# A change to a kernel

A Trainium2 kernel in Tile for eight cores. Each change is traced through the code before it is run; then its result is given, and at the end why.

## The inputs

From the reference program:

~~~python
D_MODEL = 1024
BATCH = 1
SEQ = 1024
DEPTH = 1
DEC_BATCH = 1
DEC_SEQ = 512
PAST_LEN = 128
D_FF = 2816
N_HEADS_A = 8
N_KV_A = 2
HEAD_DIM_A = 64
GROUP_A = N_HEADS_A // N_KV_A
WINDOW = 128
BLOCK = 128
N_HEADS_B = 8
Q_LORA = 256
KV_LORA = 128
NOPE_B = 64
ROPE_B = 32
QK_DIM_B = NOPE_B + ROPE_B
V_DIM_B = 64
ROPE_THETA = 10000.0
EPS = 1e-6
A_Q = N_HEADS_A * HEAD_DIM_A
A_KV = N_KV_A * HEAD_DIM_A
IN_WIDTH = A_Q + 2 * A_KV + Q_LORA + KV_LORA + ROPE_B
MIX_WIDTH = N_HEADS_A * HEAD_DIM_A + N_HEADS_B * V_DIM_B
N_MOD = 9
kernel_name = "hymba_swa_mla_macaron_adaln_encoder"
_drawn_inputs = setup_float32
def setup_float32(seed: int = 0) -> dict:
    key = jax.random.key(0)
    ks = jax.random.split(key, 32)
    f32 = jnp.float32
    def nrm(k, shape, std):
        return jax.random.normal(k, shape, f32) * std
    def gain(k, dim):
        return 1.0 + 0.02 * jax.random.normal(k, (DEPTH, dim), f32)
    L = DEPTH
    return {
        "x_prompt": nrm(ks[0], (BATCH, SEQ, D_MODEL), 1.0),
        "x_sample": nrm(ks[1], (DEC_BATCH, DEC_SEQ, D_MODEL), 1.0),
        "c_prompt": nrm(ks[2], (BATCH, D_MODEL), 1.0),
        "c_sample": nrm(ks[3], (DEC_BATCH, D_MODEL), 1.0),
        "ada_w": nrm(ks[4], (L, D_MODEL, N_MOD * D_MODEL), D_MODEL ** -0.5),
        "ada_b": nrm(ks[5], (L, N_MOD * D_MODEL), 0.02),
        "ffn1_norm": gain(ks[6], D_MODEL),
        "ffn1_wg": nrm(ks[7], (L, D_MODEL, D_FF), D_MODEL ** -0.5),
        "ffn1_wu": nrm(ks[8], (L, D_MODEL, D_FF), D_MODEL ** -0.5),
        "ffn1_wd": nrm(ks[9], (L, D_FF, D_MODEL), D_FF ** -0.5),
        "mix_norm": gain(ks[10], D_MODEL),
        "w_in": nrm(ks[11], (L, D_MODEL, IN_WIDTH), D_MODEL ** -0.5),
        "swa_q_norm": gain(ks[12], HEAD_DIM_A),
        "swa_k_norm": gain(ks[13], HEAD_DIM_A),
        "swa_sink": nrm(ks[14], (L, N_HEADS_A), 0.5),
        "mla_q_lora_norm": gain(ks[15], Q_LORA),
        "mla_w_uq": nrm(ks[16], (L, Q_LORA, N_HEADS_B * QK_DIM_B), Q_LORA ** -0.5),
        "mla_kv_lora_norm": gain(ks[17], KV_LORA),
        "mla_w_ukv": nrm(ks[18], (L, KV_LORA, N_HEADS_B * (NOPE_B + V_DIM_B)), KV_LORA ** -0.5),
        "mla_q_norm": gain(ks[19], QK_DIM_B),
        "mla_k_norm": gain(ks[20], QK_DIM_B),
        "w_out": nrm(ks[21], (L, MIX_WIDTH, D_MODEL), MIX_WIDTH ** -0.5),
        "ffn2_norm": gain(ks[22], D_MODEL),
        "ffn2_wg": nrm(ks[23], (L, D_MODEL, D_FF), D_MODEL ** -0.5),
        "ffn2_wu": nrm(ks[24], (L, D_MODEL, D_FF), D_MODEL ** -0.5),
        "ffn2_wd": nrm(ks[25], (L, D_FF, D_MODEL), D_FF ** -0.5),
        "final_norm": gain(ks[26], D_MODEL),
    }
def setup_float32(seed=0):
    import zlib
    import numpy as np
    out = dict(_drawn_inputs(seed))
    spreads = {}
    factors = {'ffn1_norm': 6.682,
     'mix_norm': 8.0,
     'swa_q_norm': 8.0,
     'swa_k_norm': 8.0,
     'swa_sink': 8.0,
     'mla_q_lora_norm': 8.0,
     'mla_kv_lora_norm': 8.0,
     'mla_q_norm': 8.0,
     'mla_k_norm': 8.0,
     'ffn2_norm': 7.522,
     'final_norm': 2.823}
    for name, (base, spread) in spreads.items():
        noise = np.random.default_rng([zlib.crc32(name.encode()), seed]).standard_normal(out[name].shape)
        drawn = base * np.exp(spread * noise) if base else spread * noise
        out[name] = __import__('jax').numpy.asarray(drawn.astype(out[name].dtype))
    for name, factor in factors.items():
        out[name] = (out[name] * factor).astype(out[name].dtype)
    return out
def setup_inputs():
    return {k: jnp.asarray(v).astype(jnp.bfloat16) for k, v in setup_float32(0).items()}
~~~

## The kernel

This version passes the check below. Parts that the changes do not touch are left out, as marked.

~~~python
from contextlib import ExitStack
import numpy as np
import ml_dtypes
from concourse import mybir
import concourse.bass as bass
BF = mybir.dt.bfloat16
F32 = mybir.dt.float32
H = mybir.dt.float16
AF = mybir.ActivationFunctionType
OP = mybir.AluOpType
AX = mybir.AxisListType
SET_LE = "natural_log_exp_and_others"
SET_SI = "silu_and_others"
EPS = 1e-6
AMP = 16.0
def input_shard_spec():
    m = ("core_a", "core_b", "hbm")
    return {"x_prompt": (None, m, None), "x_sample": (None, m, None)}
def _const_tables():
    eye = np.eye(128)
    def rot(n, d):
        r = np.zeros((128, 128))
        for b in range(n):
            for i in range(d // 2):
                r[b * d + i + d // 2, b * d + i] = -1
                r[b * d + i, b * d + i + d // 2] = 1
        return r
    bo = np.kron(np.eye(2), np.ones((64, 64)))
    bo32 = np.kron(np.eye(4), np.ones((32, 32)))
    eh = np.zeros((128, 224))
    eh[:, 96:128] = 1
    sel = np.zeros((128, 4, 96))
    pl = np.zeros((128, 4, 96))
    for h in range(4):
        sel[32 * h, h, :] = 1
        for i in range(32):
            pl[32 * h + i, h, 64 + i] = 1
    cst = np.concatenate([eye, rot(2, 64), rot(4, 32), bo, np.ones((128, 128)),
                          sel.reshape(128, 384), pl.reshape(128, 384), bo32, eh], axis=1).astype(np.float16)
    trig = np.zeros((8, 128, 4, 192))
    mask = np.full((8, 128, 704), -1e30)
    for p in range(8):
        pos = np.concatenate([p * 128 + np.arange(128), p * 64 + np.arange(64)])
        i1 = 10000.0 ** (-np.arange(0, 64, 2) / 64)
        i2 = 10000.0 ** (-np.arange(0, 32, 2) / 32)
        a1 = i1[np.arange(128) % 32][:, None] * pos[None]
        a2 = i2[np.arange(128) % 16][:, None] * pos[None]
        trig[p] = np.stack([np.cos(a1), np.sin(a1), np.cos(a2), np.sin(a2)], axis=1)
        q = p * 128 + np.arange(128)[:, None]
        k = (p - 1) * 128 + np.arange(384)[None]
        mask[p, :, 0:384][(np.abs(q - k) <= 128) & (k >= 0) & (k < 1024)] = 0
        q = p * 64 + (np.arange(128) % 64)[:, None]
        k = (p - 2) * 64 + np.arange(320)[None]
        mask[p, :, 384:704][(np.abs(q - k) <= 128) & (k >= 0) & (k < 512)] = 0
    return cst, trig.astype(np.float16).reshape(8, 128, 768), mask.astype(ml_dtypes.bfloat16)
def kernel(tc, ins, outs):
    nc = tc.nc
    ALL = [list(range(8))]
    cst_np, trig_np, mask_np = _const_tables()
    cst_d = nc.inline_tensor(cst_np, name="cst_t")
    trig_d = nc.inline_tensor(trig_np, name="trig_t")
    mask_d = nc.inline_tensor(mask_np, name="mask_t")
    W = {k: ins[k][0] for k in ("ada_w", "ffn1_wg", "ffn1_wu", "ffn1_wd", "w_in", "mla_w_uq", "mla_w_ukv",
                                "w_out", "ffn2_wg", "ffn2_wu", "ffn2_wd")}
    with tc.sbuf_pool(name="one", bufs=1) as pool, \
            tc.sbuf_pool(name="wf", bufs=3) as wpool, \
            tc.sbuf_pool(name="act", bufs=2) as apool:
        PS = {}
        stk = {}
        def psum_phase(nb, nsm):
            if "s" in stk:
                stk.pop("s").close()
            if nb + nsm == 0:
                return
            es = ExitStack()
            PS["sm"] = es.enter_context(tc.psum_pool(name="psm", bufs=nsm, reuse_waits="tile"))
            if nb:
                PS["big"] = es.enter_context(tc.psum_pool(name="pb", bufs=nb, reuse_waits="tile"))
            stk["s"] = es
        psum_phase(2, 4)
        def big(dtype=F32):
            return PS["big"].tile([128, 1024], F32, name="big", tag="big")
        def small():
            return PS["sm"].tile([128, 512], F32, name="sm", tag="sm")
        def smallh(dtype):
            return PS["sm"].tile([128, 1024], dtype, name="smh", tag="sm")
        pid = nc.sync.partition_id()
        def tab(name):
            tc.stamp_issue_order_token(tc.keep_in_program_order(nc.scalar.preload_act_table_set(name)).ins, "acttab")
        strict = [True]
        def act(out, in_, func, **kw):
            i = nc.scalar.activation(out, in_, func, **kw)
            if strict[0] and func in (AF.Ln, AF.Exp, AF.Silu):
                tc.stamp_issue_order_token(i.ins, "acttab")
            return i
        def after(ins_, dep):
            tc.add_manual_dep(ins_.ins, dep.ins.name, mybir.DependencyInfo(
                mybir.DependencyClass.Sync, mybir.DependencyReason.DATA))
        crow = pool.tile([16, 128], BF, name="crow")
        nc.sync.dma_start(out=crow[0:8, :], in_=ins["c_prompt"][0].rearrange("(k p) -> k p", p=128))
        nc.sync.dma_start(out=crow[8:16, :], in_=ins["c_sample"][0].rearrange("(k p) -> k p", p=128))
        tab(SET_SI)
        cst = pool.tile([128, 1760], H, name="cst")
        nc.scalar.dma_start(out=cst[:, 0:128], in_=cst_d[:, 0:128])
        ada1 = wpool.tile([128, 8, 256], BF, name="ada1", tag="wg")
        nc.sync.dma_start(out=ada1[:], in_=W["ada_w"][:, bass.ds(pid * 256, 256)].rearrange("(c p) f -> p c f", p=128))
        xA = pool.tile([128, 1536], BF, name="xA", tag="ks")[:, 0:1024]
        xB = pool.tile([128, 1040], BF, name="xB", tag="vs")[0:64, 0:1024]
        nc.scalar.dma_start(out=xA, in_=ins["x_prompt"][0])
        nc.scalar.dma_start(out=xB, in_=ins["x_sample"][0])
        prow0 = pool.tile([8, 128], BF, name="prow0")
        nc.scalar.dma_start(out=prow0[:], in_=ins["ffn1_norm"][0].rearrange("(k p) -> k p", p=128))
        adab = pool.tile([2, 1152], BF, name="adab")
        nc.sync.dma_start(out=adab[:, 0:256], in_=ins["ada_b"][0, bass.ds(pid * 256, 256)].partition_broadcast(2))
        prow = pool.tile([48, 128], BF, name="prow")
        sinkb = pool.tile([128, 8], BF, name="sinkb")
# ... lines 117 to 121 left out
        ONES = cst[:, 512:640]
        SEL = cst[:, 640:1024].rearrange("p (h m) -> p h m", h=4)
        BO32 = cst[:, 1408:1536]
        EH = cst[:, 1536:1760]
        PLC = cst[:, 1024:1408].rearrange("p (h m) -> p h m", h=4)
        identb = pool.tile([128, 128], BF, name="identb")
        nc.vector.tensor_copy(identb[:], ident)
        cb = pool.tile([128, 4], F32, name="cb")
        for i, v in enumerate((EPS, 64 * EPS, 96 * EPS)):
            nc.vector.memset(cb[:, i:i + 1], v)
        pc = smallh(BF)
        nc.tensor.transpose(pc[:, 0:16], crow[:], identb[0:16, 0:16])
        sc = pool.tile([128, 16], H, name="sc")
# ... lines 135 to 140 left out
        m1 = pool.tile([2, 256], H, name="m1")
        m1_done = nc.vector.tensor_tensor(m1[:], pm1[0:2, 0:256], adab[:, 0:256], OP.add)
        G1t = pool.tile([128, 8, 8, 192], H, name="G1t", tag="T2")
        G1 = G1t[0:2].rearrange("p a b c -> p (a b c)")[:, 0:2048].rearrange("p (r f) -> p r f", r=8)
        with tc.collective(replica_groups=ALL, shared_outs=[G1], sems=1) as cc:
            (r,) = cc.sems
            cc.remote_dma_broadcast_einops(G1, m1[:], remote_sem=r, repeat="R p f -> S p R f")
            cc.wait_inc(r, 16, acquire=[G1])
        par = pool.tile([128, 48], F32, name="par")
        pp0 = smallh(BF)
        nc.tensor.transpose(pp0[:, 0:8], prow0[:], identb[0:8, 0:8])
        nc.vector.tensor_copy(par[:, 0:8], pp0[:, 0:8])
        sinkB = pool.tile([128, 4], BF, name="sinkB")
        def late_params(gatei):
            def d(**kw):
                after(nc.gpsimd.dma_start(**kw), gatei)
            after(nc.sync.dma_start(out=adab[:, 256:640], in_=ins["ada_b"][0, bass.ds(pid * 384 + 2048, 384)].partition_broadcast(2)), gatei)
            after(nc.sync.dma_start(out=adab[:, 640:1152], in_=ins["ada_b"][0, bass.ds(pid * 512 + 5120, 512)].partition_broadcast(2)), gatei)
            after(nc.sync.dma_start(out=cst[:, 128:1760], in_=cst_d[:, 128:1760]), gatei)
            for i, n in enumerate(("mix_norm", "ffn2_norm", "final_norm")):
                d(out=prow[8 * i + 8:8 * i + 16, :], in_=ins[n][0].rearrange("(k p) -> k p", p=128))
            d(out=prow[32:34, :], in_=ins["mla_q_lora_norm"][0].rearrange("(k p) -> k p", p=128))
# ... lines 163 to 171 left out
        def late_params2():
            pp = smallh(BF)
            after(nc.tensor.transpose(pp[:, 0:48], prow[:], identb[0:48, 0:48]), mm_last[0])
            nc.vector.tensor_copy(par[:, 8:48], pp[:, 8:48])
            nc.vector.memset(par[64:96, 37:38], 1.0)
            after(nc.vector.tensor_copy(sinkB[0:64, :], sinkb[0:64, 0:4]), mm_last[0])
            after(nc.vector.tensor_copy(sinkB[64:128, :], sinkb[64:128, 4:8]), mm_last[0])
        MpA = pool.tile([128, 8, 97], H, name="MpA")
        MpB = pool.tile([128, 4, 97], H, name="MpB")
        nc.gpsimd.memset(MpA[:], 0.0)
        nc.gpsimd.memset(MpB[:], 0.0)
        xres = pool.tile([128, 8, 192], F32, name="xres")
        hbuf = pool.tile([128, 8, 256], H, name="hbuf")
        xn_t = pool.tile([128, 4096], H, name="xn_t", tag="T5")
        xnA = xn_t[:, 0:1024]
        xnB = xn_t[0:64, 1024:2048]
        sq = pool.tile([128, 1536], BF, name="sqd", tag="sq3")
        st = pool.tile([128, 8], F32, name="st")
        act(sq[:, 0:1024], xA, AF.Square, accum_out=st[:, 0:1])
        act(sq[0:64, 0:1024], xB, AF.Square, accum_out=st[0:64, 1:2])
        for (n, col, xx, xn) in ((128, 0, xA, xnA), (64, 1, xB, xnB)):
            act(st[0:n, 2 + col:3 + col], st[0:n, col:col + 1], AF.Ln, scale=1.0 / 1024, bias=cb[0:n, 0:1])
            act(st[0:n, 4 + col:5 + col], st[0:n, 2 + col:3 + col], AF.Exp, scale=-0.5)
            nc.vector.tensor_scalar(xn, xx, st[0:n, 4 + col:5 + col], None, OP.mult)
        pxA = smallh(H)
        pxB = smallh(H)
# ... lines 198 to 200 left out
        mods = pool.tile([128, 72, 2], F32, name="mods")
        Am = pool.tile([128, 3, 8, 2], F32, name="Am")
        id2 = cst[0:2, 0:2]
        def expand(G, k0, n):
            pmx = small()
            for k in range(n):
                nc.tensor.matmul(pmx[:, 2 * k:2 * k + 2], G[:, k * 128:k * 128 + 128], id2, start=True, stop=True)
            return nc.vector.tensor_copy(mods[:, k0:k0 + n, :], pmx[:, 0:2 * n].rearrange("p (k s) -> p k s", s=2))
        ag1_done = expand(G1.rearrange("p r f -> p (r f)"), 0, 16)
        def make_A(i):
            nc.vector.scalar_tensor_tensor(Am[:, i], mods[:, 24 * i + 8:24 * i + 16, :], 1.0,
                                           par[:, 8 * i:8 * i + 8].unsqueeze(2).to_broadcast([128, 8, 2]), OP.add, OP.mult)
        make_A(0)
        for c in range(8):
            for s, (lo, hi) in enumerate(((0, 128), (128, 192))):
                src = pxA[:, c * 128:c * 128 + 128] if s == 0 else pxB[:, c * 64:c * 64 + 64]
                if s == 0:
                    h1_done = nc.vector.tensor_scalar(hbuf[:, c, lo:hi], src, Am[:, 0, c, s:s + 1], mods[:, c, s:s + 1], OP.mult, OP.add)
                else:
                    act(hbuf[:, c, lo:hi], src, AF.Identity, scale=Am[:, 0, c, s:s + 1], bias=mods[:, c, s:s + 1])
        pxr = big()[:, 0:512].bitcast(BF)
# ... lines 222 to 227 left out
        gate = pool.tile([128, 3, 8, 2], F32, name="gate")
        mm_last = [None]
        CORD = (0, 2, 4, 6, 1, 3, 5, 7)
        q_done = [None]
        def ffn(wgn, wun, wdn, gi, pre, hook, evac):
            wg, wu, wd = W[wgn], W[wun], W[wdn]
            tab(SET_SI)
            dn = [big(), big()]
            acc = [dn[c // 4][:, (c % 4) // 2 * 512 + (c % 2) * 192:(c % 4) // 2 * 512 + (c % 2) * 192 + 192] for c in range(8)]
            late = []
            for g in range(11):
                tg = wpool.tile([128, 8, 256], BF, name="wg", tag="wg")
                tu = wpool.tile([128, 8, 256], BF, name="wu", tag="wu")
                td = wpool.tile([128, 2, 1024], BF, name="wd", tag="wd")
                d1 = nc.sync.dma_start(out=tg[:], in_=wg[:, g * 256:g * 256 + 256].rearrange("(c p) f -> p c f", p=128))
                d2 = nc.sync.dma_start(out=tu[:], in_=wu[:, g * 256:g * 256 + 256].rearrange("(c p) f -> p c f", p=128))
                d3 = nc.sync.dma_start(out=td[:], in_=wd[g * 256:g * 256 + 256, :].rearrange("(j p) f -> p j f", p=128))
                if gi == 0 and g < 3:
                    for d in (d1, d2, d3)[1 if g == 0 else 0:]:
                        after(d, m1_done)
                if gi == 2 and g < 3:
                    for d in (d1, d2, d3):
                        after(d, q_done[0])
                pre(g)
                for j in range(2):
                    pg = small()
                    for c in range(8):
                        nc.tensor.matmul(pg[:, 0:192], tg[:, c, j * 128:j * 128 + 128], hbuf[:, c, 0:192], start=(c == 0), stop=(c == 7))
                    for c in range(8):
                        mm_last[0] = nc.tensor.matmul(pg[:, 192:384], tu[:, c, j * 128:j * 128 + 128], hbuf[:, c, 0:192], start=(c == 0), stop=(c == 7))
                    s = apool.tile([128, 192], F32, name="s", tag="s")
                    act(s[:], pg[:, 0:192], AF.Silu)
                    a = apool.tile([128, 192], H, name="a", tag="a", bufs=4)
                    nc.vector.scalar_tensor_tensor(a[:], s[:], 1.0 / AMP, pg[:, 192:384], OP.mult, OP.mult)
                    if g < 9:
                        first = g == 0 and j == 0
                        for c in range(8):
                            nc.tensor.matmul(acc[c], td[:, j, c * 128:c * 128 + 128], a[:], start=(first and c % 2 == 0), stop=False,
                                             skip_group_check=True)
                    else:
                        late.append((td, j, a))
                hook(g)
            tab(SET_LE)
            for i, (td, j, a) in enumerate(late[0:3]):
                for c in range(8):
                    nc.tensor.matmul(acc[c], td[:, j, c * 128:c * 128 + 128], a[:], start=False, stop=False, skip_group_check=True)
            td, j, a = late[3]
            for c in CORD:
                nc.tensor.matmul(acc[c], td[:, j, c * 128:c * 128 + 128], a[:], start=False, stop=True, skip_group_check=True)
            for n, c in enumerate(CORD):
                evac(c, acc[c], gi, n)
        def residual(c, src, gi, n):
            nc.vector.scalar_tensor_tensor(xres[:, c, 0:128], src[:, 0:128], gate[:, gi, c, 0:1], xres[:, c, 0:128], OP.mult, OP.add)
            if n % 2:
                nc.vector.scalar_tensor_tensor(xres[:, c, 128:192], src[:, 128:192], gate[:, gi, c, 1:2], xres[:, c, 128:192], OP.mult, OP.add)
            else:
                t = apool.tile([128, 64], F32, name="rt", tag="rt", bufs=3)
                act(t[:], src[:, 128:192], AF.Copy, scale=gate[:, gi, c, 1:2])
                nc.gpsimd.tensor_tensor(xres[:, c, 128:192], xres[:, c, 128:192], t[:], OP.add)
        def square(out, c, n):
            if n in (1, 3, 5):
                nc.gpsimd.tensor_tensor(out, xres[:, c], xres[:, c], OP.mult)
            else:
                act(out, xres[:, c], AF.Square)
        sqt = {}
        def resid_sq(c, src, gi, n):
            residual(c, src, gi, n)
            if n == 0:
                sqt["sq"] = pool.tile([128, 1536], BF, name="sqx", tag="sq3")[:].rearrange("p (c f) -> p c f", c=8)
                sqt["p"] = small()
            square(sqt["sq"][:, c], c, n)
            nc.tensor.matmul(sqt["p"][:, 0:192], ONES, sqt["sq"][:, c], start=(n == 0), stop=(n == 7))
        def rstd_of():
            p = sqt["p"]
            r = pool.tile([128, 192], F32, name="rstd", tag="rstd")
            act(r[:], p[:, 0:192], AF.Ln, scale=1.0 / 1024, bias=cb[:, 0:1])
            act(r[:], r[:], AF.Exp, scale=-0.5)
            return r
        def modnorm(i):
            r = rstd_of()
            for c in range(8):
                t = apool.tile([128, 192], H, name="mt", tag="mt", bufs=4)
                eng = nc.gpsimd if c in (3, 6) else nc.vector
                eng.tensor_tensor(t[:], xres[:, c], r[:], OP.mult)
                for s, (lo, hi) in enumerate(((0, 128), (128, 192))):
                    if c % 2:
                        nc.vector.tensor_scalar(hbuf[:, c, lo:hi], t[:, lo:hi], Am[:, i, c, s:s + 1], mods[:, 24 * i + c, s:s + 1], OP.mult, OP.add)
                    else:
                        act(hbuf[:, c, lo:hi], t[:, lo:hi], AF.Identity, scale=Am[:, i, c, s:s + 1], bias=mods[:, 24 * i + c, s:s + 1])
        wmix = {}
        trig = pool.tile([128, 4, 192], H, name="trig")
        mask = pool.tile([128, 704], BF, name="mask")
        wq = pool.tile([128, 8, 512], BF, name="wq", tag="wqt")
        wqr = pool.tile([128, 2, 256], BF, name="wqr")
        ada2t = pool.tile([128, 8192], BF, name="ada2t", tag="T1")
        ada2 = ada2t[:, 0:3072].rearrange("p (c f) -> p c f", c=8)
        G2t = pool.tile([128, 8, 2, 520], H, name="G2t", tag="T3")
        G2 = G2t[0:2].rearrange("p a b c -> p (a b c)")[:, 0:3072].rearrange("p (r f) -> p r f", r=8)
        def pre1(g):
            if g == 1:
                after(nc.sync.dma_start(out=ada2, in_=W["ada_w"][:, bass.ds(pid * 384 + 2048, 384)].rearrange("(c p) f -> p c f", p=128)), m1_done)
                late_params(m1_done)
            if g == 10:
                wi = W["w_in"].rearrange("(c p) f -> p c f", p=128)
                after(nc.sync.dma_start(out=wmix["in"], in_=wi[:, :, 512:1184]), mm_last[0])
                after(nc.sync.dma_start(out=wmix["ukv"], in_=W["mla_w_ukv"]), mm_last[0])
                after(nc.sync.dma_start(out=trig[:], in_=trig_d[bass.ds(pid, 1)].rearrange("o p (k f) -> (o p) k f", k=4)), mm_last[0])
                after(nc.sync.dma_start(out=wmix["stg"][:], in_=wi[:, :, 0:512]), mm_last[0])
                after(nc.sync.dma_start(out=wmix["uq"], in_=W["mla_w_uq"].rearrange("(c p) f -> p c f", p=128)), mm_last[0])
                after(nc.sync.dma_start(out=mask[:], in_=mask_d[bass.ds(pid, 1)].rearrange("o p f -> (o p) f")), mm_last[0])
        def hook1(g):
            if g == 3:
# ... lines 340 to 342 left out
                m2 = pool.tile([2, 512], H, name="m2")
                nc.vector.tensor_tensor(m2[:, 0:384], pm[0:2, 0:384], adab[:, 256:640], OP.add)
                with tc.collective(replica_groups=ALL, shared_outs=[G2], sems=1) as cc:
                    (r,) = cc.sems
                    cc.remote_dma_broadcast_einops(G2, m2[:, 0:384], remote_sem=r, repeat="R p f -> S p R f")
                    cc.wait_inc(r, 16, acquire=[G2])
            if g == 8:
                late_params2()
                expand(G2.rearrange("p r f -> p (r f)"), 16, 24)
                make_A(1)
                nc.vector.tensor_scalar(gate[:, 0], mods[:, 16:24, :], 0.5 * AMP, None, OP.mult)
                wm = pool.tile([128, 8192], BF, name="wm", tag="T1")
                wmix["in"] = wm[:, 0:5376].rearrange("p (c f) -> p c f", c=8)
                wmix["uq"] = wm[:, 5376:6912].rearrange("p (c f) -> p c f", c=2)
                wmix["ukv"] = wm[:, 6912:7936]
                wmix["stg"] = pool.tile([128, 8, 512], BF, name="wqs", tag="T5")
        ffn("ffn1_wg", "ffn1_wu", "ffn1_wd", 0, pre1, hook1, resid_sq)
        ada2b = []
        for i in range(2):
            t_ = wpool.tile([128, 8, 256], BF, name="ada2b", tag=("wg", "wu")[i])
            nc.sync.dma_start(out=t_[:].rearrange("p a b -> p (a b)").rearrange("p (c f) -> p c f", c=4),
                              in_=W["ada_w"][512 * i:512 * i + 512, bass.ds(pid * 512 + 5120, 512)].rearrange("(c p) f -> p c f", p=128))
            ada2b.append(t_)
        w_in, wuq, wukv = wmix["in"], wmix["uq"], wmix["ukv"]
# ... lines 367 to 370 left out
        for c in range(8):
            nc.gpsimd.tensor_copy(wq[:, c].rearrange("p (h g d) -> p h g d", g=2, h=4),
                                  wmix["stg"][:, c].rearrange("p (g h d) -> p h g d", g=2, h=4))
        uq4 = wuq.rearrange("p c (h d) -> p c h d", h=8)
        for c in range(2):
            nc.gpsimd.tensor_copy(wqr[:, c].rearrange("p (h d) -> p h d", h=8), uq4[:, c, :, 64:96])
            nc.gpsimd.memset(uq4[:, c, :, 64:96], 0.0)
        smallsend = pool.tile([128, 448], H, name="ssend")
        sg = pool.tile([128, 12, 448], H, name="sg")
        for lo in (0, 10):
            nc.gpsimd.memset(sg[:, lo:lo + 2, :], 0.0)
        Ksend = pool.tile([128, 8, 192], H, name="Ksend", tag="ks")[0:96]
        Vsend = pool.tile([128, 2, 520], H, name="Vsend", tag="vs")
        nc.gpsimd.memset(Vsend[:], 1.0)
        Kg = pool.tile([128, 8, 8, 192], H, name="Kg", tag="T2")[0:97]
        nc.gpsimd.memset(Kg[96:97], 1.0)
        Vg = pool.tile([128, 8, 2, 520], H, name="Vg", tag="T3")
        Qm = pool.tile([97, 8, 192], H, name="Qm")
        def zmm(out, sel):
            for c in range(8):
                nc.tensor.matmul(out, sel(c), hbuf[:, c, 0:192], start=(c == 0), stop=(c == 7))
        def rs(p_in, n, nt, nfe, folded, tag):
            t = apool.tile([128, 2, 192], F32, name="rsl", tag="rsl")[0:n, 0:nt]
            o = apool.tile([128, 2, 192], H, name="rso", tag=tag)[0:n, 0:nt]
            if folded:
                act(t, p_in, AF.Ln, bias=cb[0:n, 1:2] if nfe == 64 else cb[0:n, 2:3])
            else:
                act(t, p_in, AF.Ln, scale=1.0 / nfe, bias=cb[0:n, 0:1])
            act(o, t, AF.Exp, scale=-0.5)
            return o
        def pair(p):
            return p[:, 0:384].rearrange("p (t f) -> p t f", t=2)
        zc = small()
        zmm(zc[:, 0:192], lambda c: w_in[:, c, 512:640])
        zmm(zc[:, 192:384], lambda c: w_in[:, c, 0:128])
        ze = small()
        zmm(ze[0:96, 0:192], lambda c: w_in[:, c, 576:672])
        for s in range(2):
            for c in range(8):
# ... lines 410 to 413 left out
        ckq = apool.tile([128, 192], BF, name="ckq")
# ... lines 415 to 418 left out
        ckn = pool.tile([128, 256], H, name="ckn")
        nc.vector.scalar_tensor_tensor(ckn[:, 0:192], zc[:, 0:192], par[:, 34:35], rck[:, 0], OP.mult, OP.mult)
        nc.vector.tensor_copy(ckn[:, 192:256], ckn[:, 128:192])
        def rope_front(pzv, nt, gcol):
            zg = apool.tile([128, 2, 192], H, name="zg", tag="zg", bufs=3)[:, 0:nt]
            zz = apool.tile([128, 2, 192], BF, name="zq", tag="zq", bufs=3)[:, 0:nt]
            act(zz, pzv, AF.Square)
            nc.vector.tensor_scalar(zg, pzv, par[:, gcol:gcol + 1], None, OP.mult)
            return zg, zz
        def rope_back(zg, p_rot, nt, r, C, S, outap):
            t1 = apool.tile([128, 2, 192], H, name="t1", tag="t1")[:, 0:nt]
            nc.vector.tensor_tensor(t1, p_rot, S.to_broadcast([128, nt, 192]), OP.mult)
            nc.vector.tensor_tensor(zg, zg, C.to_broadcast([128, nt, 192]), OP.mult)
            if r is None:
                nc.vector.tensor_tensor(outap, zg, t1, OP.add)
            else:
                nc.vector.tensor_tensor(zg, zg, t1, OP.add)
                nc.vector.tensor_tensor(outap, zg, r, OP.mult)
# ... lines 437 to 442 left out
        rope_back(zg, pkk[:, 192:384].unsqueeze(1), 1, rk_, trig[:, 0:1], trig[:, 1:2], smallsend[:, 256:448].unsqueeze(1))
        with tc.collective(replica_groups=ALL, shared_outs=[sg[:, 2:10, :]], sems=1) as cc:
            (r0,) = cc.sems
            cc.remote_dma_broadcast_einops(sg[:, 2:10, :], smallsend[:], remote_sem=r0, repeat="R p f -> S p R f")
            cc.wait_inc(r0, 16, acquire=[sg[:, 2:10, :]])
        krg = pool.tile([96, 192], H, name="krg")
        krq = pool.tile([96, 192], BF, name="krq")
        nc.gpsimd.memset(krg[:], 0.0)
        nc.gpsimd.memset(krq[:], 0.0)
        nc.vector.tensor_scalar(krg[64:96, :], ze[64:96, 0:192], par[64:96, 38:39], None, OP.mult)
        act(krq[64:96, :], ze[64:96, 0:192], AF.Square)
        pkr = small()
        nc.tensor.matmul(pkr[0:96, 0:192], R32[0:96, 0:96], krg[:], start=True, stop=True)
        krt = pool.tile([96, 192], H, name="krt")
# ... lines 457 to 459 left out
        for j in range(2):
            zmm(zd[:, 192 * j:192 * j + 192], lambda c: w_in[:, c, 256 + 128 * j:384 + 128 * j])
        cqq = apool.tile([128, 2, 192], BF, name="cqq")
        act(cqq[:], pair(zd), AF.Square)
# ... lines 464 to 467 left out
        cqn = pool.tile([128, 2, 192], H, name="cqn")
# ... lines 469 to 472 left out
        for s in range(2):
            pv = small()
            nc.tensor.matmul(pv[:, 0:512], ckn[:, 128 * s:128 * s + 128], wv[:, :, 64:128], start=True, stop=True)
            if s == 0:
                nc.vector.tensor_copy(Vs[:, s, :, 0:64], pv[:, 0:512].rearrange("p (h d) -> p h d", h=8))
            else:
                act(Vs[:, s, :, 0:64], pv[:, 0:512].rearrange("p (h d) -> p h d", h=8), AF.Copy)
        knq = pool.tile([128, 1536], BF, name="knq", tag="otk")[0:64].rearrange("p (c f) -> p c f", c=8)
        def heads_pre(pre, sqt_, dst, nrow, gcol):
            for hp in range(4):
                pv_ = pair(small())
                pre(hp, pv_)
                act(sqt_[:, 2 * hp:2 * hp + 2, :], pv_[0:64], AF.Square)
                o_ = dst[0:nrow, 2 * hp:2 * hp + 2, :]
                if hp % 2:
                    act(o_, pv_[0:nrow], AF.Copy, scale=par[0:nrow, gcol:gcol + 1])
                else:
                    nc.vector.tensor_scalar(o_, pv_[0:nrow], par[0:nrow, gcol:gcol + 1], None, OP.mult)
        def heads_scale(first_l, first_r, sqt_, dst, folded, tag):
            ss = small()
# ... lines 493 to 504 left out
        def k_pre(hp, pv_):
            for h in range(2):
                nc.tensor.matmul(pv_[0:64, h, :], wv[:, 2 * hp + h, 0:64], ckn[:, 0:192], start=True, stop=True)
        nc.gpsimd.tensor_copy(Ksend[64:96], krg[64:96, :].unsqueeze(1).to_broadcast([32, 8, 192]))
        heads_pre(k_pre, knq, Ksend, 64, 38)
        heads_scale(ONES[0:96, :], krq[:].unsqueeze(1).to_broadcast([96, 2, 192]), knq, Ksend, False, "rs2")
        with tc.collective(replica_groups=ALL, shared_outs=[Kg[0:96], Vg[:]], sems=2) as cc:
            r1, r2 = cc.sems
            cc.remote_dma_broadcast_einops(Vg[:].rearrange("p r s f -> p r (s f)"), Vsend[:].rearrange("p s f -> p (s f)"), remote_sem=r2, repeat="R p f -> S p R f")
            cc.remote_dma_broadcast_einops(Kg[0:96].rearrange("p r h f -> p r (h f)"), Ksend.rearrange("p h f -> p (h f)"), remote_sem=r1, repeat="R p f -> S p R f")
            cc.wait_inc(r1, 16, acquire=[Kg[0:96]])
            cc.wait_inc(r2, 16, acquire=[Vg[:]])
        for i in range(2):
            for j in range(2):
                zmm(zq[i][:, 192 * j:192 * j + 192], lambda c: wq[:, c, 128 * (2 * i + j):128 * (2 * i + j) + 128])
        pm = small()
        for c in range(8):
            nc.tensor.matmul(pm[0:2, 0:512], scv[:, c, :], ada2b[c // 4][:].rearrange("p a b -> p (a b)")[:, (c % 4) * 512:(c % 4) * 512 + 512], start=(c == 0), stop=(c == 7))
        m3 = pool.tile([2, 512], H, name="m3")
        nc.vector.tensor_tensor(m3[:], pm[0:2, 0:512], adab[:, 640:1152], OP.add)
        G3 = pool.tile([128, 4096], H, name="G3", tag="T5")[0:2].rearrange("p (r f) -> p r f", r=8)
        with tc.collective(replica_groups=ALL, shared_outs=[G3], sems=1) as cc:
            (r3,) = cc.sems
            cc.remote_dma_broadcast_einops(G3, m3[:], remote_sem=r3, repeat="R p f -> S p R f")
            cc.wait_inc(r3, 16, acquire=[G3])
        qs = pool.tile([128, 4, 192], H, name="qs")
        for i in range(2):
# ... lines 532 to 546 left out
        qrr = pool.tile([128, 2, 192], H, name="qrr")
        rope_back(qrg, pair(prr), 2, None, trig[:, 2:3], trig[:, 3:4], qrr[:])
        qnq = pool.tile([128, 1536], BF, name="qnq", tag="sq3")[0:64].rearrange("p (c f) -> p c f", c=8)
        def q_pre(hp, pv_):
            for hh in range(2):
                h = 2 * hp + hh
                nc.tensor.matmul(pv_[0:96, hh], PLC[:, h % 4, :], qrr[:, h // 4], start=True, stop=False)
                for c in range(2):
                    nc.tensor.matmul(pv_[0:96, hh], uqv[:, c, h, :], cqn[:, c], start=False, stop=(c == 1))
        heads_pre(q_pre, qnq, Qm, 96, 37)
        heads_scale(BO32, qrq, qnq, Qm, True, "rs2")
        w_out = pool.tile([128, 8192], BF, name="w_out", tag="T1")[:].rearrange("p (c f) -> p c f", c=8)
        nc.sync.dma_start(out=w_out, in_=W["w_out"].rearrange("(c p) f -> p c f", p=128))
        psum_phase(2, 4)
        oT = pool.tile([128, 1536], H, name="oT", tag="otk")[:].rearrange("p (c f) -> p c f", c=8)
        pv_reg = nc.vector.partition_id()
        kwA = pool.tile([128, 3, 128], H, name="kwA")
        vwA = pool.tile([128, 3, 128], H, name="vwA")
        kwB = pool.tile([128, 5, 64], H, name="kwB")
        vwB = pool.tile([128, 3, 128], H, name="vwB")
# ... lines 567 to 577 left out
        MS = {mybir.EngineType.PE, mybir.EngineType.Activation, mybir.EngineType.DVE}
        sw = [dict() for _ in range(4)]
        def s_score(t):
            S = big()
            Sv = S[:].rearrange("p (b f) -> p b f", b=2)
            S2 = PS["sm"].tile([128, 512], F32, name="sb", tag="sb", bufs=2)
# ... lines 584 to 593 left out
        def s_max(t):
            mx = apool.tile([128, 4], F32, name="mx", tag="mx", bufs=3)
            nc.vector.tensor_reduce(mx[:, 0:2], sw[t]["S"][:, :, 0:385], AX.X, OP.max, negate=True)
            nc.vector.tensor_reduce(mx[:, 2:3], sw[t]["S2"][:, 0:321], AX.X, OP.max, negate=True)
            sw[t]["mx"] = mx
        def s_exp(t):
            mx = sw[t]["mx"]
            sm = apool.tile([128, 4], F32, name="smx", tag="smx", bufs=3)
            P = apool.tile([128, 3, 386], H, name="P", tag="P")
            for i in range(2):
                act(P[:, i, 0:385], sw[t]["S"][:, i, 0:385], AF.Exp, bias=mx[:, i:i + 1], accum_out=sm[:, i:i + 1])
            act(P[:, 2, 0:321], sw[t]["S2"][:, 0:321], AF.Exp, bias=mx[:, 2:3], accum_out=sm[:, 2:3])
            sw[t].update(P=P, sm=sm)
        def s_diag(t):
            sm = sw[t]["sm"]
            nc.vector.reciprocal(sm[:, 0:3], sm[:, 0:3])
            dg = apool.tile([128, 3, 128], H, name="dg", tag="dg")
            for i in range(3):
                nc.vector.tensor_scalar(dg[:, i], ident, sm[:, i:i + 1], None, OP.mult)
            sw[t]["dg"] = dg
        def s_tr(t):
            P, dg = sw[t]["P"], sw[t]["dg"]
            PT = apool.tile([128, 3, 384], H, name="PT", tag="PT")
            for i in range(3):
                pt = PS["sm"].tile([128, 512], F32, name="pt", tag="pt", bufs=2)
                n = nk if i == 2 else (128, 128, 128)
                for k in range(3):
                    nc.tensor.matmul(pt[0:n[k], 128 * k:128 * k + 128], P[:, i, 128 * k:128 * k + n[k]], dg[:, i], start=True, stop=True)
                if i < 2:
                    act(PT[:, i], pt[:, 0:384], AF.Copy)
                else:
                    act(PT[:, 2, 0:256], pt[:, 0:256], AF.Copy)
                    act(PT[0:64, 2, 256:384], pt[0:64, 256:384], AF.Copy)
            sw[t]["PT"] = PT
        def s_pv(t):
            lo = 64 * (t % 2)
            PT = sw[t]["PT"]
            po = PS["sm"].tile([128, 512], F32, name="po", tag="pt", bufs=2)
# ... lines 632 to 658 left out
        make_A(2)
        nc.vector.tensor_scalar(gate[:, 1], mods[:, 40:48, :], 1.0, None, OP.mult)
        nc.vector.tensor_scalar(gate[:, 2], mods[:, 64:72, :], 0.5 * AMP, None, OP.mult)
        VgB = pool.tile([128, 8, 512], BF, name="VgB", tag="wqt")[:].rearrange("p a b -> p (a b)")[:, 0:2080].bitcast(H).rearrange("p (i f) -> p i f", i=4)
        vgp = Vg[:].rearrange("p (i e) s f -> p e i s f", e=2)
        nc.gpsimd.tensor_copy(VgB[0:64], vgp[0:64, 0, :, 1, :])
        nc.gpsimd.tensor_copy(VgB[64:128], vgp[64:128, 1, :, 1, :])
        oA = pool.tile([128, 8, 64], H, name="oA")
        oB = pool.tile([64, 8, 64], H, name="oB")
        rA = pool.tile([128, 16], F32, name="rA")
# ... lines 669 to 671 left out
        def m_max(h):
            S = big()
            if h < 8:
                for b in range(2):
                    nc.tensor.matmul(S[:, 512 * b:512 * b + 512], Qm[0:96, h, 0:128], Kg[0:96, 4 * b:4 * b + 4, h, 0:128], start=True, stop=True)
                nc.vector.tensor_reduce(MpA[:, h, 96:97], S[:], AX.X, OP.max, negate=True)
            else:
                u = h - 8
                for i in (0, 1):
                    for j in range(2):
                        hh = 4 * u + 2 * i + j
                        nc.tensor.matmul(S[64 * j:64 * j + 64, 512 * i:512 * i + 512], Qm[0:96, hh, 128:192], Kg[0:96, :, hh, 128:192], start=True, stop=True)
                nc.vector.tensor_reduce(MpB[:, 2 * u:2 * u + 2, 96], S[:].rearrange("p (i f) -> p i f", i=2), AX.X, OP.max, negate=True)
        def m_row(p):
            pma = small()
            n = 2 if p < 4 else 4
            for i in range(n):
                nc.tensor.matmul(pma[0:97, 128 * i:128 * i + 128], MpA[:, 2 * p + i, :] if p < 4 else MpB[:, i, :], ident, start=True, stop=True)
            if p < 4:
                act(Qm[96:97, 2 * p:2 * p + 2, 0:128], pma[96:97, 0:256].rearrange("p (h f) -> p h f", h=2), AF.Copy)
            else:
                act(Qm[96:97, :, 128:192], pma[96:97, 0:512].rearrange("p (h f) -> p h f", h=8), AF.Copy)
        def m_exp(h):
            S = big()
            if h < 8:
                for s in range(8):
                    nc.tensor.matmul(S[:, 128 * s:128 * s + 128], Kg[0:97, s, h, 0:128], Qm[0:97, h, 0:128], start=True, stop=True)
            else:
                Sv = S[:].rearrange("p (h i q) -> p h i q", h=4, i=4)
                for h4 in range(4):
                    hh = 4 * (h - 8) + h4
                    for i in range(4):
                        for e in range(2):
                            nc.tensor.matmul(Sv[64 * e:64 * e + 64, h4, i, :], Kg[0:97, 2 * i + e, hh, 128:192], Qm[0:97, hh, 128:192], start=True, stop=True)
            PM = apool.tile([128, 1024], H, name="PM", tag="PM")
            act(PM[:], S[:], AF.Exp)
            ml[h] = PM
        def m_pv(h):
            PM = ml[h]
            if h < 8:
                if h % 2 == 0:
                    ml["po"] = small()
                po = ml["po"]
                i = h % 2
                for s in range(8):
                    nc.tensor.matmul(po[:, 65 * i:65 * i + 65], PM[:, 128 * s:128 * s + 128], Vga[:, s, 0, h, :], start=(s == 0), stop=(s == 7))
                if i == 1:
                    u = h // 2
                    pov = po[:, 0:130].rearrange("p (h d) -> p h d", h=2)
                    rr = rA[:, 2 * u:2 * u + 2].unsqueeze(2)
                    nc.vector.reciprocal(rr, pov[:, :, 64:65])
                    nc.vector.tensor_tensor(oA[:, 2 * u:2 * u + 2, :], pov[:, :, 0:64], rr.to_broadcast([128, 2, 64]), OP.mult)
            else:
                hq = h - 8
                PMv = PM[:].rearrange("p (h i q) -> p h i q", h=4, i=4)
                po = small()
                for h4 in range(4):
                    for i in range(4):
                        nc.tensor.matmul(po[0:64, 65 * h4:65 * h4 + 65], PMv[:, h4, i, :], VgBv[:, i, 4 * hq + h4, :], start=(i == 0), stop=(i == 3))
                pov = po[0:64, 0:260].rearrange("p (h d) -> p h d", h=4)
                rr = rA[0:64, 8 + 4 * hq:12 + 4 * hq].unsqueeze(2)
                nc.vector.reciprocal(rr, pov[:, :, 64:65])
                nc.vector.tensor_tensor(oB[:, 4 * hq:4 * hq + 4, :], pov[:, :, 0:64], rr.to_broadcast([64, 4, 64]), OP.mult)
        def m_tr(u):
            pt = smallh(H)
            if u < 4:
                nc.tensor.transpose(pt[:, 0:128], oA[:, 2 * u:2 * u + 2, :].rearrange("p h d -> p (h d)"), ident)
                nc.vector.tensor_copy(oT[:, 4 + u, 0:128], pt[:, 0:128])
            else:
                for i in range(4):
                    nc.tensor.transpose(pt[:, 64 * i:64 * i + 64], oB[:, 2 * i:2 * i + 2, :].rearrange("p h d -> p (h d)"), ident[0:64, 0:64])
                nc.vector.tensor_copy(oT[:, 4:8, 128:192], pt[:, 0:256].rearrange("p (i f) -> p i f", i=4))
        U = (8, 9, 0, 1, 2, 3, 4, 5, 6, 7)
        with tc.manual_schedule(engines=MS):
            for k in range(14):
                if k < 10:
                    m_max(U[k])
                if 3 <= k < 13:
                    m_exp(U[k - 3])
                if k % 2 == 0 and 2 <= k <= 10:
                    m_row((4, 0, 1, 2, 3)[k // 2 - 1])
                if k >= 4:
                    m_pv(U[k - 4])
                if k >= 6 and k % 2 == 0:
                    m_tr((4, 0, 1, 2)[k // 2 - 3])
        psum_phase(0, 8)
        yt = [small() for _ in range(4)]
        yv = [yt[d // 2][:, 192 * (d % 2):192 * (d % 2) + 192] for d in range(8)]
        for k in range(7):
            for d in CORD:
                nc.tensor.matmul(yv[d], w_out[:, k, 128 * d:128 * d + 128], oT[:, k, :], start=(k == 0 and d % 2 == 0), stop=False, skip_group_check=True)
        m_tr(3)
        for d in CORD:
            nc.tensor.matmul(yv[d], w_out[:, 7, 128 * d:128 * d + 128], oT[:, 7, :], start=False, stop=True, skip_group_check=True)
        for n, d in enumerate(CORD):
            resid_sq(d, yv[d], 1, n)
        modnorm(2)
        fin = {}
        def resid_final(c, src, gi, n):
            residual(c, src, gi, n)
            if n == 0:
                fin["sq"] = pool.tile([128, 1536], BF, name="sqf", tag="sq3")[:].rearrange("p (c f) -> p c f", c=8)
                fin["p"] = small()
                fin["A"] = smallh(H)
                fin["B"] = smallh(H)
                fin["st"] = pool.tile([128, 8], F32, name="stf")
            square(fin["sq"][:, c], c, n)
            y = apool.tile([128, 192], H, name="yc", tag="mt", bufs=4)
            nc.vector.tensor_scalar(y[:], xres[:, c], par[:, 24 + c:25 + c], None, OP.mult)
            nc.tensor.transpose(fin["A"][:, 128 * c:128 * c + 128], y[:, 0:128], ident)
            nc.tensor.transpose(fin["B"][0:64, 128 * c:128 * c + 128], y[:, 128:192], ident)
            nc.tensor.matmul(fin["p"][:, 0:1], fin["sq"][:, c, 0:128], ONES[:, 0:1], start=(n == 0), stop=False, skip_group_check=True)
            nc.tensor.matmul(fin["p"][0:64, 1:2], fin["sq"][:, c, 128:192], ONES[:, 0:1], start=False, stop=(n == 7), skip_group_check=True)
        psum_phase(2, 4)
        strict[0] = True
        ffn("ffn2_wg", "ffn2_wu", "ffn2_wd", 2, lambda g: None, lambda g: None, resid_final)
        yA = pool.tile([128, 1536], BF, name="yA", tag="ks")[:, 0:1024]
        yB = pool.tile([128, 1040], BF, name="yB", tag="vs")[0:64, 0:1024]
        rf = []
        for col, n in ((0, 128), (1, 64)):
            a_, b_ = fin["st"][0:n, 2 + col:3 + col], fin["st"][0:n, 4 + col:5 + col]
            act(a_, fin["p"][0:n, col:col + 1], AF.Ln, scale=1.0 / 1024, bias=cb[0:n, 0:1])
            act(b_, a_, AF.Exp, scale=-0.5)
            rf.append(b_)
        nc.vector.tensor_scalar(yA, fin["A"][:], rf[0], None, OP.mult)
        act(yB, fin["B"][0:64, :], AF.Copy, scale=rf[1])
        YA = pool.tile([128, 8, 8, 192], BF, name="YA", tag="T2")[:].rearrange("p a b c -> p (a b c)")[:, 0:8192].rearrange("p (r f) -> p r f", r=8)
        YB = pool.tile([128, 8, 2, 520], BF, name="YB", tag="T3")[0:64].rearrange("p a b c -> p (a b c)")[:, 0:8192].rearrange("p (r f) -> p r f", r=8)
        with tc.collective(replica_groups=ALL, shared_outs=[YA, YB], sems=2) as cc:
            r0, r1 = cc.sems
            cc.remote_dma_broadcast_einops(YA, yA, remote_sem=r0, repeat="R p f -> S p R f")
            cc.remote_dma_broadcast_einops(YB, yB, remote_sem=r1, repeat="R p f -> S p R f")
            cc.wait_inc(r0, 16, acquire=[YA])
            cc.wait_inc(r1, 16, acquire=[YB])
        nc.sync.dma_start(out=outs[0][0].rearrange("(r p) f -> p r f", p=128), in_=YA)
        nc.scalar.dma_start(out=outs[1][0].rearrange("(r p) f -> p r f", p=64), in_=YB)
        psum_phase(0, 0)
~~~

## The check

Each version is built for the chip and then run in the instruction-level simulator with its race detector on. The run must end, and the outputs must be finite and agree with the reference within bounds. A version can fail by a data race, a semaphore race, a deadlock, NaN or inf, wrong values, a read of memory that it has not written, or a refusal by the build. The simulator fills memory that was never written with NaN and refuses most reads of bytes that still belong to an earlier tile. Tile gives a tile its slot at its first write; tiles of one tag take their slots in the order in which the code first writes them, while other ready work may be reordered; a deadlock over slots is found when the kernel is built.

## Change 1, to the kernel above

~~~diff
--- before.py
+++ after.py
@@ -3,6 +3,9 @@
 import ml_dtypes
 from concourse import mybir
 import concourse.bass as bass
+from concourse.libnrt import PhysicalAddress
+from concourse.replica_groups import logical_to_physical_core_id
+from concourse.kernels.custom_comms.operand import get_peer_info
 BF = mybir.dt.bfloat16
 F32 = mybir.dt.float32
 H = mybir.dt.float16
@@ -797,12 +800,23 @@
         act(yB, fin["B"][0:64, :], AF.Copy, scale=rf[1])
         YA = pool.tile([128, 8, 8, 192], BF, name="YA", tag="T2")[:].rearrange("p a b c -> p (a b c)")[:, 0:8192].rearrange("p (r f) -> p r f", r=8)
         YB = pool.tile([128, 8, 2, 520], BF, name="YB", tag="T3")[0:64].rearrange("p a b c -> p (a b c)")[:, 0:8192].rearrange("p (r f) -> p r f", r=8)
+        nc.sync.dma_start(out=outs[0][0, 0:128, :], in_=yA)
+        nc.scalar.dma_start(out=outs[1][0, 0:64, :], in_=yB)
         with tc.collective(replica_groups=ALL, shared_outs=[YA, YB], sems=2) as cc:
-            r0, r1 = cc.sems
-            cc.remote_dma_broadcast_einops(YA, yA, remote_sem=r0, repeat="R p f -> S p R f")
-            cc.remote_dma_broadcast_einops(YB, yB, remote_sem=r1, repeat="R p f -> S p R f")
-            cc.wait_inc(r0, 16, acquire=[YA])
-            cc.wait_inc(r1, 16, acquire=[YB])
-        nc.sync.dma_start(out=outs[0][0].rearrange("(r p) f -> p r f", p=128), in_=YA)
-        nc.scalar.dma_start(out=outs[1][0].rearrange("(r p) f -> p r f", p=64), in_=YB)
+            for arm in tc.SwitchCoreId([mybir.EngineType.Pool], n=128):
+                r = arm.logical % 8
+                adr = [PhysicalAddress.from_phys(logical_to_physical_core_id(arm.logical - r + i, arm.node_id_4), node_id=arm.node_id_4)
+                       for i in range(8)]
+                peer = [get_peer_info(adr[i], adr[0]) for i in range(8)]
+                if r:
+                    for i, (Y, y) in enumerate(((YA, yA), (YB, yB))):
+                        cc.remote_dma(Y[:, r, :], y, remote_sem=cc.sems[i], pid=peer[r].peer_pid,
+                                      routing_id=peer[r].peer_routing_id, dma_engine_mask=peer[r].peer_dma_mask)
+                else:
+                    cc.wait_entry_barrier(synchronizes=[YA, YB])
+                    n = sum(bin(peer[i].peer_dma_mask).count("1") for i in range(1, 8))
+                    cc.wait_inc(cc.sems[0], n, acquire=[YA])
+                    cc.wait_inc(cc.sems[1], n, acquire=[YB])
+        nc.sync.dma_start(out=outs[0][0, 128:1024, :].rearrange("(r p) f -> p r f", p=128), in_=YA[:, 1:8])
+        nc.scalar.dma_start(out=outs[1][0, 64:512, :].rearrange("(r p) f -> p r f", p=64), in_=YB[:, 1:8])
         psum_phase(0, 0)
~~~

### Trace

1. Hunks in order.
 - The imports add `PhysicalAddress`, `logical_to_physical_core_id` and `get_peer_info`.
 - Two local DMAs are added before the collective: `outs[0][0, 0:128, :]` from `yA` (tag "ks") and `outs[1][0, 0:64, :]` from `yB` (tag "vs").
 - The two broadcasts and the two waits of 16 become a `tc.SwitchCoreId` on Pool. Arms with `r` nonzero call `cc.remote_dma` into `Y[:, r, :]`. The arm with `r` zero calls `wait_entry_barrier` and two `wait_inc` of `n`.
 - The closing DMAs now write rows 128:1024 and 64:512 from `YA[:, 1:8]` and `YB[:, 1:8]` (tags "T2" and "T3"). They stand outside the switch.

2. Shapes of the local stores. `yA` is [128, 1024] bf16, and `outs[0][0, 0:128, :]` is 128 rows of 1024. `yB` is [64, 1024], and its target is 64 rows of 1024. Source and destination agree in shape. The producers are `nc.vector.tensor_scalar(yA, ...)` and `act(yB, ...)`, both earlier in the code, and Tile's tracking makes each DMA wait on its producer. Both DMAs only read, so the later remote send of the same bytes does not conflict with them.

3. Do the local and the closing stores overlap in DRAM? `outs[0]` gets rows 0..127 from the first and 128..1023 from the second: 7 blocks of 128 are 896 rows. `outs[1]` gets 0..63 and 64..511: 7 blocks of 64 are 448. The ranges are disjoint, so no order between them is needed. The rearrangement "(r p) f -> p r f" puts partitions outermost on both sides, with shapes [128, 7, 1024] and [64, 7, 1024]. That matches the slices.

4. Space. `YA` keeps [128, 8, 8, 192] bf16, 24576 bytes per partition, of which 8192 elements (16384 bytes) are used. `YB` keeps 16640 bytes, of which 16384 are used. No tile is new, so nothing grows.

5. The switch arms, by hand. With arm.logical = 0, r = 0: eight addresses are built, and the arm waits. With arm.logical = 3, r = 3: `adr[0]` is logical core 0, and two sends go to `YA[:, 3, :]` and `YB[:, 3, :]` at `peer[3]`. With arm.logical = 7, r = 7: the block is `Y[:, 7, :]`, elements 7168..8191, inside the view. Seven senders fill seven disjoint blocks of core 0, numbered 1 to 7. No two senders meet in one byte. Block 0 is filled by nobody, and no closing DMA reads it.

6. Semaphore totals on core 0. Does one wait cover all seven senders? `n` sums the set bits of `peer[i].peer_dma_mask` for i = 1..7, and each sender passes that same `peer[r].peer_dma_mask`. If every selected engine posts one increment, `cc.sems[0]` reaches exactly n when all seven blocks of `YA` have landed, and `cc.sems[1]` does the same for `YB`. The Trainium skill, in DMA: Bandwidth & Descriptors, says each participating engine's last descriptor is an ordered +1 that lands after that engine's data, so only the full total means all data landed. The wait asks for the full total. Whether a remote send adds exactly the popcount is settled by the builder, not by a printed line.

7. Can a sender write before core 0 has released `Kg` and `Vg`, the earlier owners of "T2" and "T3"? The collective names `shared_outs=[YA, YB]`, and core 0 calls `wait_entry_barrier(synchronizes=[YA, YB])`. The sending arms contain no explicit call of that kind. Before the change the broadcasts carried none either, which leaves the send's own handshake to the collective. The printed lines neither show nor refute it, so no fault is claimed here.

8. Waits that went with the removed block. Before, every core ran `cc.wait_inc(r0, 16, acquire=[YA])` and the matching one for `YB`, and every core received eight blocks. Now only the `r` zero arm acquires. What do the closing DMAs meet on core 3?

9. On core 3 the program still runs `nc.sync.dma_start(out=outs[0][0, 128:1024, :]..., in_=YA[:, 1:8])`. Who writes those bytes in core 3's own SBUF? `cc.remote_dma(Y[:, r, :], y, ...)` with `pid=peer[r].peer_pid` names the peer built with `adr[0]`, so its bytes land on core 0. No other core sends to core 3, since every sender's target is `adr[0]`. There is no memset of `YA` and no local copy. Hence no block of 1..7 is written on core 3, nor on cores 1, 2, 4, 5, 6 and 7.

10. What do these bytes hold instead? The printed owners of "T2" are `G1t`, used on partitions 0:2, then `Kg`, cut to `[0:97]`. Partitions 0..96 hold old keys that belonged to `Kg`. Partitions 97..127 of that slot receive no write from any printed line, so they hold the NaN fill. `Vg` fills "T3" on all 128 partitions with 16640 bytes each, so `YB[0:64, 1:8]` on those cores covers bytes of the earlier tile `Vg`.

11. Could the read be skipped on those cores? The two closing DMAs stand after the `with` block and outside `for arm in tc.SwitchCoreId(...)`, so every core issues them. Could the declaration as shared output close it? It states that peers write the buffer, but no increment and no data arrive there on cores 1..7, and no `acquire` runs in their arms. It could at most hide the stale bytes, not supply them.

12. Neighbours on the engines. The added DMA on sync precedes the last DMA on sync, and the one on scalar precedes the last on scalar, with no shared bytes. The Pool arms carry sends and waits, and no later Pool work depends on an unfilled semaphore. No hang follows: core 0's waits are met by seven senders, and cores 1..7 wait for no data.

13. Weighing. On core 0 the gather is complete and the rows are right. On cores 1..7 the last DMAs read bytes that nothing wrote under the name `YA` or `YB`, on every schedule. The forecast is a refused read of stale or never-written memory, with NaN in rows 128 and up of those cores' outputs if the read were let through. The remaining doubt is that those cores' reads and outputs may not be judged, since only core 0's copy is meant to be complete; in that case the version would pass.

Verdict before the run: it reads memory that it has not written, or goes out of bounds (chance of passing: 30 in 100).

### Result

The version read memory that it had not written, or went out of bounds.

~~~text
concourse.bass_interp.WorkerFailure: Worker process crashed during simulation: 2 (exit code 1), 7 (exit code 1), 8 (exit code 1)
Worker 2 raised RuntimeError: Attempt to read data for sbuf tensor YA_3127 (id: 327) accessed memory that's potentially conflicting with
- Kg_1153 (line 388, id: 138)
(The other workers' errors are in this exception's `raised`, and on stderr.)
~~~

## Trying a fix

Steps 9 and 10 found this fault: YA_3127 is the closing DMA's source, and Kg_1153 is the earlier "T2" owner whose bytes no sender replaced. Worker 2's error is printed; those of 7 and 8 are cut. Only the core with remainder 0 may run either closing store.

~~~diff
--- before.py
+++ after.py
@@ -818,5 +818,7 @@
                     cc.wait_inc(cc.sems[0], n, acquire=[YA])
                     cc.wait_inc(cc.sems[1], n, acquire=[YB])
-        nc.sync.dma_start(out=outs[0][0, 128:1024, :].rearrange("(r p) f -> p r f", p=128), in_=YA[:, 1:8])
-        nc.scalar.dma_start(out=outs[1][0, 64:512, :].rearrange("(r p) f -> p r f", p=64), in_=YB[:, 1:8])
+        for arm in tc.SwitchCoreId([mybir.EngineType.Pool], n=128):
+            if arm.logical % 8 == 0:
+                nc.gpsimd.dma_start(out=outs[0][0, 128:1024, :].rearrange("(r p) f -> p r f", p=128), in_=YA[:, 1:8])
+                nc.gpsimd.dma_start(out=outs[1][0, 64:512, :].rearrange("(r p) f -> p r f", p=64), in_=YB[:, 1:8])
         psum_phase(0, 0)
~~~

Only core 0 now reads blocks 1 to 7, and both reads still wait for the acquired counts. The other seven cores read neither buffer. No tile is added. The risks are a plain Pool DMA inside a switch arm, the semaphore totals that the crash hid, and a check that also judges rows 128 and up on the other cores. They leave a moderate chance. Chance of passing: 66 in 100.

The patched version passed the check.

The run confirms that keeping both closing stores to the core with remainder 0 cures the fault, and that the `n` it waits for is met; the patched version was not run on a chip. Cores 1 to 7 keep their sends and their local rows. Given up is the use of two queues: both closing stores now leave from Pool, behind a second switch. "Only the core with remainder 0 may run either closing store" holds only while nothing fills the blocks elsewhere.

## Why change 1 failed

The deciding rule is the checker's: most reads of bytes that still belong to an earlier tile are refused, these closing DMAs' reads among them. The join pads every arm's count to the largest total, but padding brings no bytes. In the original kernel each core received and acquired all eight blocks. On a chip (not run) cores 1 to 7 would likely store whatever their slots hold in rows that the check does not compare, so likely only the checker objects.

The trace in hindsight. Steps 9 to 11 decided it: they find the blocks unwritten on cores 1 to 7 and the closing DMAs issued there all the same.

Step 10 is false in one detail: partition 96 of the old `Kg` holds no keys but the 1.0 of `nc.gpsimd.memset(Kg[96:97], 1.0)`. The refusal does not turn on it.

Step 12 is false in "The Pool arms carry sends and waits" as far as `wait_inc` goes: by default it executes nothing, and the counts hold the later closing DMAs. Its "cores 1..7 wait for no data" misses that the join pads their counts up to core 0's `n`; no hang follows either way. The "no increment" of step 11 likewise holds only for increments sent by peers.

Step 13's closing doubt is settled. "In that case the version would pass" is false: the read is refused whatever rows are judged. The patched version passes although no line stores rows 128 and up of `outs[0]`, or 64 and up of `outs[1]`, on cores 1 to 7, which indicates that those rows are not compared. The open handshake of step 7 and the popcount of step 6 stand unchanged in the patched version.

To carry over. When an all-to-all push becomes a gather to one core, list for every other core who still writes the receive buffers, and check that the bytes of each read placed after the per-core switch are filled on that core, by a local write or by a peer, since a padded count brings no bytes.
